# A change to a kernel

A Trainium2 kernel in raw Bass. Each change is traced through the code before it is run; then its result is given, and at the end why.

## The inputs

From the reference program:

~~~python
D_MODEL = 2048
BATCH = 1
SEQ = 256
DEPTH = 1
HEAD_DIM = 128
N_Q_HEADS = 8
N_KV_HEADS = 2
GQA_GROUP = N_Q_HEADS // N_KV_HEADS
ATTN_WIDTH = N_Q_HEADS * HEAD_DIM
KV_WIDTH = N_KV_HEADS * HEAD_DIM
WINDOW = 128
BLOCK = 128
SPAN = BLOCK + 2 * WINDOW
N_BUCKETS = 32
MAX_DISTANCE = 128
POOL_SIZES = (2, 4, 8, 16)
N_POOL_GROUPS = len(POOL_SIZES)
POOL_WIDTH = D_MODEL // 2
POOL_GROUP_WIDTH = POOL_WIDTH // N_POOL_GROUPS
SPLIT_WIDTHS = (ATTN_WIDTH, KV_WIDTH, KV_WIDTH, ATTN_WIDTH, POOL_WIDTH, POOL_WIDTH)
SPLIT_POINTS = tuple(int(s) for s in np.cumsum(SPLIT_WIDTHS)[:-1])
IN_WIDTH = int(sum(SPLIT_WIDTHS))
N_BRANCHES = 2
EPS = 1e-6
NEG_INF = -1e30
HEAD_DIM_A = 64
HQ_A = 16
HKV_A = 4
GQA_GROUP_2 = HQ_A // HKV_A
ROPE_THETA = 10000.0
H_B = 4
DK_B = D_MODEL // 2 // H_B
DV_B = D_MODEL // H_B
GK_RANK = 16
GK_NORMALIZER = 16.0
CHUNK = 64
D_FF = ((8 * D_MODEL // 3 + 255) // 256) * 256
CONV_WIDTH = 3
Q_A = HQ_A * HEAD_DIM_A
KV_A = HKV_A * HEAD_DIM_A
def setup_inputs(seed=0):
    out = dict(first_inputs(seed))
    for name, value in second_inputs(seed + 1).items():
        if name != "x":
            out[name + "_2"] = value
    return out
def setup_inputs(seed=0):
    import zlib
    import numpy as np
    out = dict(_drawn_inputs(seed))
    spreads = {}
    factors = {'rel_bias_table': 8.0,
     'pre_norm_g': 8.0,
     'post_norm_g': 8.0,
     'attn_sink': 8.0,
     'pool_scale': 8.0,
     'w_branch_attn': 4.642,
     'b_merge': 8.0,
     'mix_norm_pre_2': 5.105,
     'mix_norm_post_2': 8.0,
     'attn_sinks_2': 64.0,
     'b_gk_2': 4.331,
     'gla_norm_2': 8.0,
     'ffn_norm_pre_2': 21.434,
     'ffn_norm_post_2': 34.958,
     'conv_b_2': 21.545}
    for name, (base, spread) in spreads.items():
        noise = np.random.default_rng([zlib.crc32(name.encode()), seed]).standard_normal(out[name].shape)
        drawn = base * np.exp(spread * noise) if base else spread * noise
        out[name] = jnp.asarray(drawn.astype(out[name].dtype))
    for name, factor in factors.items():
        out[name] = (out[name] * factor).astype(out[name].dtype)
    return out
~~~

## The kernel

This version passes the check below. Parts that the changes do not touch are left out, as marked.

~~~python
from contextlib import ExitStack
import numpy as np
import concourse.bass as bass
from concourse import mybir
F32 = mybir.dt.float32
F32R = mybir.dt.float32r
I32 = mybir.dt.int32
ALU = mybir.AluOpType
ACT = mybir.ActivationFunctionType
AX = mybir.AxisListType
P = 128
T = 256
D = 2048
KT = D // P
QUAD = 4
SLAB = 2048
# ... lines 17 to 24 left out
FF = 5632
FT = FF // P
# ... lines 27 to 68 left out
class Group:
    def __init__(self, w, col, step, slabs, operand, evac, tiles=QUAD, chunks=QUAD, bank0=0, **kw):
        self.w, self.col, self.step, self.slabs, self.operand, self.evac = w, col, step, slabs, operand, evac
# ... lines 72 to 77 stand in the diff
        self.mod, self.pre, self.post = mod, pre, post
        self.slabs = sum(g.slabs for g in groups)
        self.tiles = sum(g.tiles for g in groups)
        self.list = [(g, s) for g in groups for s in range(g.slabs)]
def build(nc, A, out):
    ctx = ExitStack()
    with ctx:
        base = nc.sbuf_base + (-nc.sbuf_base) % 64
        KB = 1024
        top = [base]
        def at(name, shape, dt, off):
            return nc.alloc_sbuf_tensor_at(name, shape, dt, offset=off)
# ... lines 90 to 94 left out
        WST = at("w_stage", [P, 4, SLAB], F32, take(32 * KB))
        WH = at("w_hi", [P, 2, SLAB], F32R, take(16 * KB))
        WL = at("w_lo", [P, 2, SLAB], F32R, take(16 * KB))
        o_hl = take(32 * KB)
        HL = at("operand_main", [P, 16, 2 * T], F32R, o_hl)
        OX = at("late_rows", [P, 32, T], F32, o_hl)
        o_proj = take(60 * KB)
        PROJ = at("proj", [P, 60, T], F32, o_proj)
        o_opa = take(16 * KB)
        OPA = at("operand_attn", [P, 8, 2 * T], F32R, o_opa)
# ... lines 105 to 110 stand in the diff
        SQ = at("quad_work", [P, 2, QUAD * T], F32, o_ex)
        SC = at("scores", [P, 2, 2, T], F32, o_ex)
# ... lines 113 to 118 left out
        COL = at("columns", [P, 680], F32, take(2720))
        MODV = at("mod_cols", [P, 9 * KT], F32, take(576))
        AFF = at("affine_cols", [P, 3 * KT], F32, take(192))
        CSI = at("c_silu", [P, 2 * KT], F32, take(128))
        IDENT = at("identity", [P, P], F32, take(512))
        ONES = at("ones", [P, P], F32, take(512))
        RS = at("rstd", [P, T], F32, take(1024))
# ... lines 126 to 134 left out
        G = [psum(f"gemm{m}") for m in range(4)]
        X = [psum(f"extra{m}") for m in range(4)]
        names = {}
        def sem(name):
            if name not in names:
                names[name] = ctx.enter_context(nc.semaphore(name))
            return names[name]
# ... lines 142 to 149 stand in the diff
                   ("conv_b_2", 88), None, ("conv_w0", 88), None, ("conv_w1", 88), None, ("conv_w2", 88)]
        col, packs, at_row, at_col = {}, [[]], 0, 0
        for v in vectors:
# ... lines 153 to 161 left out
        NP = len(packs)
        pack_rows = [sum(n for _, _, n in p) for p in packs]
        ROWS = proj_tile("vector_rows", [P, NP, P], F32, 40)
# ... lines 165 to 177 left out
        gp = lambda c, w=w_in, s=512, tile=None: Group(w, c, s, 4, "main", "proj", tile=c // P if tile is None else tile)
        attn_hooks = lambda o, a: {o + s: [(f"attn{s + 1}", a)] for s in range(4)}
        attn_late = lambda o, a: {o + 3: [("attn5", a)]}
        segs = []
# ... lines 182 to 198 left out
        g2 = lambda c, t: Group(w_in2, c, 512, 4, "main", "proj", tile=t)
        segs.append(Segment("gk", 1, [Group(w_in2, 5632, 0, 4, "main", "proj", tiles=1, bank0=3, tile=59)],
                            pre=[("prep_h", 1)], post=[("gla_gate", 0)]))
# ... lines 202 to 204 left out
            segs.append(Segment(name, 2, [Group(w_in2, 1536 + 1024 * kv0, 1024, 4, "main", "proj", tile=12 + 8 * kv0, tile_step=8),
                                          Group(w_in2, 2048 + 1024 * kv0, 1024, 4, "main", "proj", tile=16 + 8 * kv0, tile_step=8)],
                                hooks={**attn_hooks(0, pair[0]), **attn_hooks(4, pair[1])},
                                late={**attn_late(0, pair[0]), **attn_late(4, pair[1])},
                                mod=mod, post=[] if kv0 else [("mod_end", 5)]))
# ... lines 210 to 220 left out
        for name, n, first in (("up_first", 1, 0), ("up", 10, 1)):
# ... lines 222 to 227 left out
        for name, n, first in (("down", 3, 0), ("down_last", 1, 3)):
            segs.append(Segment(name, n, [Group(A["w_down_2"][0], P * (4 * first + j), 512, 4, "hid", "late", tiles=1,
                                                chunks=11, bank0=j, tile=4 * first + j) for j in range(4)],
                                post=[("resid", 2)] if first else []))
        s0 = t0 = m0 = g0 = n0 = b0 = 0
        for sg in segs:
# ... lines 234 to 246 left out
        mod_b = [col["b_ada"] + 16 * p for p in range(3)] + [col["b_mod_2"] + 16 * p for p in range(6)]
        def part_csi(part):
            return 0 if part < 3 else KT
        norm_of = {("prep_h", 0): 0, ("resid", 0): 1, ("prep_h", 1): 2, ("resid", 1): 3, ("prep_h", 2): 4, ("resid", 2): 5}
        def landed(sg, i, s):
            return 16 * (MOD0_ROWS // 4 + sg.slab0 // 4 + s // 4 + 1) + i * (16 * (sg.slabs // 4))
# ... lines 253 to 261 left out
        def positive(eng, s, value):
            if isinstance(value, int):
                if value > 0:
                    eng.wait_ge(s, value)
            else:
                eng.wait_ge(s, value)
        w_landed = [sem(f"slab_landed{s}") for s in range(4)]
        m_landed = [sem(f"mod_landed{s}") for s in range(2)]
        hi_made, lo_made, slab_used = sem("hi_made"), sem("lo_made"), sem("slab_used")
        bank_done, low_ready, evac_done = sem("bank_done"), sem("low_ready"), sem("evac_done")
        mod0_rows, mod_rows = sem("mod0_rows"), sem("mod_rows")
        macc_zero, mod_summed, modv_ready = sem("macc_zero"), sem("mod_summed"), sem("modv_ready")
        op_ready = sem("operand_ready")
        op_count = {}
# ... lines 276 to 279 left out
        seg_op = {"u0": ("prep_h0", 4), "branch1": ("prep_y1", 2), "out1": ("prep_merged0", 4), "gk": ("prep_h1", 4),
# ... lines 281 to 288 left out
        av_ready, y_evac, y_hi, y_done = sem("av_ready"), sem("y_evac"), sem("y_hi"), sem("y_done")
# ... lines 290 to 305 left out
        PU = proj_tile("pool_in", [P, 2, UPW], F32, 48)
# ... lines 307 to 329 left out
        VB = proj_tile("gla_v_tokens", [P, 2, DV], F32, 8)
        ST = proj_tile("gla_state", [P, 2, DV], F32, 52)
# ... lines 332 to 341 stand in the diff
        sq_ready, sq_used, sum_ready, x3_read, rs_ready = sem("sq_ready"), sem("sq_used"), sem("sum_ready"), sem("x3_read"), sem("rs_ready")
        scaled, affine, op_hi = sem("scaled"), sem("affine"), sem("operand_hi")
        r_scaled, new_x = sem("resid_scaled"), sem("new_x")
        pool_ready, pool_mixed, pool_out = sem("pool_ready"), sem("pool_mixed"), sem("pool_out")
        sg_made, sg_used, v_t, v_copied = sem("sigmoid_made"), sem("silu_made"), sem("v_transposed"), sem("v_copied")
        z_ready, z_copied, lnz, gcum = sem("z_ready"), sem("z_copied"), sem("lnz"), sem("gcum")
        sin_arg, sin_made, swapped, roped, k_dup = sem("sin_arg"), sem("sin_made"), sem("swapped"), sem("roped"), sem("k_dup")
        conv_in, conv_mid, conv_out = sem("conv_in"), sem("conv_mid"), sem("conv_out")
        conv_sig, ffn_gated, hid_val, hid_hi, hid_done = sem("conv_sig"), sem("ffn_gated"), sem("hid_val"), sem("hid_hi"), sem("hid_done")
        out_t, out_copied = sem("out_transposed"), sem("out_copied")
        gs = {k: sem("gla_" + k) for k in ("og_in", "vf", "vt", "vb", "diff", "exps", "qe", "ke", "dec", "qin", "diff2", "exp2", "ks",
                                           "kt", "ktok", "at", "atm", "o", "su", "st", "oev", "sq", "sum", "rt", "rs",
                                           "sig", "gate", "n1", "n2", "y")}
        def tiles_done(sg, i, m=0):
            return sg.tile0 + m + 1 + i * sg.tiles
        def tile_of(g, i, m):
            return g.kw["tile"] + m + i * g.kw.get("tile_step", QUAD)
        def x_tiles(r):
# ... lines 360 to 372 stand in the diff
            def mod0(p, i, j):
                w, part = mod_w[p]
                n = 16 * p + 4 * i + j if isinstance(i, int) else i * 4 + (16 * p + j)
                if not isinstance(n, int) or n >= 4:
                    sp.wait_ge(mod0_rows, n - 3)
                src = w.rearrange("(c q) n -> c q n", q=P)[bass.ds(i * 4 + j, 1), :, part * D:(part + 1) * D]
                sp.dma_start(WST[:, j, :], src.squeeze(0)).then_inc(w_landed[j], 16)
# ... lines 380 to 384 left out
            with sp.Fori(0, 4) as i:
                for j in range(4):
                    mod0(1, i, j)
            def load_slab(sg, i, di, s):
                g, q = sg.list[s]
                n = sg.slab0 + s + di * sg.slabs + i * sg.slabs
# ... lines 391 to 397 stand in the diff
                    .then_inc(w_landed[s % 4], 16)
            def load_mod_row(sg, i, r):
                part, rows, first = sg.mod
                w, sub = mod_w[part]
                n2 = sg.mod0 + 2 * r + i * (2 * rows)
                for half in range(2):
                    positive(sp, mod_rows, n2 + (half - 1))
                    c0 = sub * D + half * (D // 2)
                    src = w.rearrange("(c q) n -> c q n", q=P)[bass.ds(i * rows + (first + r), 1), :, c0:c0 + D // 2]
                    sp.dma_start(MST[:, half, :], src.squeeze(0)).then_inc(m_landed[half], 16)
            for s in range(LEAD):
                load_slab(segs[0], 0, 0, s)
            for n, sg in enumerate(segs):
                behind = mods_behind(sg)
                def body(i, last=False):
                    for s in range(sg.slabs):
# ... lines 414 to 416 left out
                        elif not last:
                            load_slab(sg, i, 1, s3 - sg.slabs)
                        elif n + 1 < len(segs):
                            load_slab(segs[n + 1], 0, 0, s3 - sg.slabs)
                        for r in behind.get(s, ()):
                            load_mod_row(sg, i, r)
                if sg.bodies > 1:
                    repeat(sp, sg.bodies - 1, body)
# ... lines 425 to 436 stand in the diff
            pool.wait_ge(line_set, 1)
            pool.dma_start(TABX[0:32, :], A["rel_bias_table"]).then_inc(start["line_in"], 16)
            pool.wait_ge(xt_copied, 8)
            pool.dma_start(resid.rearrange("t q n -> q t n"), PROJ[:, XT0:XT0 + KT, :]).then_inc(start["x_t_stored"], 16)
# ... lines 441 to 447 left out
            pool.dma_start(WP[:, :, :, :], A["w_pool_group"][0].rearrange("g (c q) d -> q g c d", q=P))\
                .then_inc(start["pool_in"], 16)
            pool.dma_start(INVC[:, :, :].rearrange("q g n -> q (g n)"), A["k_invcnt"][0].partition_broadcast(P))\
                .then_inc(start["pool_in"], 16)
            def zero_acc(part):
                pool.wait_ge(mod_summed, part + 1)
                nc.gpsimd.memset(MACC[:, :], 0.0).then_inc(macc_zero, 1)
            def stage(what, k):
# ... lines 456 to 462 left out
                if what == "rope":
# ... lines 464 to 467 left out
                    pool.dma_start(BIAS[:, :, :].rearrange("q b n -> q (b n)"), A["k_mask2"]).then_inc(start["mask_in"], 16)
# ... lines 469 to 474 left out
            def load_resid(k):
# ... lines 476 to 479 left out
                if k == 1:
                    pool.wait_ge(start["resid_stored"], 64)
                    pool.wait_ge(merge_tiles, 32)
# ... lines 483 to 493 stand in the diff
                if sg.name in ("out1", "out2", "down"):
                    load_resid({"out1": 0, "out2": 1, "down": 2}[sg.name])
                if sg.name.startswith("merge"):
                    def body(i, sg=sg):
# ... lines 498 to 501 left out
                        for b in range(2):
                            first = 255 - P * b
# ... lines 504 to 551 left out
        def _(act):
            links = [0]
            def link(ins):
                links[0] += 1
                ins.then_inc(chain["act"], 1)
                act.wait_ge(chain["act"], links[0])
            def activate(o, i_, f, **kw):
# ... lines 559 to 565 stand in the diff
                if n == 0:
                    act.dma_start(XTOK[:, :, :], A["x"][0].rearrange("(b q) n -> q b n", q=P)).then_inc(start["x_in"], 16)
            for n in range(NP):
                c0 = sum(pack_rows[:n])
                act.wait_ge(vec_t, n + 1)
                activate(COL[:, c0:c0 + pack_rows[n]], X[n % 2][:, 0:pack_rows[n]], ACT.Copy).then_inc(vec_copied, 1)
                if n == 0:
                    act.wait_ge(vec_copied, 1)
                    activate(AFF[:, 0:2 * KT], COL[:, 0:2 * KT], ACT.Sigmoid).then_inc(c_ready, 1)
            for b in range(8):
                act.wait_ge(xt_bank, b + 1)
                activate(PROJ[:, XT0 + 2 * b:XT0 + 2 * b + 2, :], X[b % 4][:, :].rearrange("q (t n) -> q t n", t=2),
                         ACT.Copy).then_inc(xt_copied, 1)
            act.wait_ge(start["line_in"], 32)
            for h in range(HEADS1):
                positive(act, line_mm, h)
                activate(TABB[:, :], TABX[:, h:h + 1].broadcast_to([33, P]), ACT.Copy).then_inc(line_col, 1)
                act.wait_ge(line_mm, h + 1)
                if h >= 2:
# ... lines 585 to 601 stand in the diff
                bank = g.bank0 + m
                if "bias" in g.kw:
                    b = BM[:, m:m + 1]
                    activate(TMP[:, bank % 2, :], G[bank][:, T:2 * T], ACT.Identity, bias=b).then_inc(low_ready, 1)
                else:
                    activate(TMP[:, bank % 2, :], G[bank][:, T:2 * T], ACT.Copy).then_inc(low_ready, 1)
            def norm(k, ready, src, src0):
# ... lines 609 to 615 left out
                activate(RS[:, :], X[3][:, 0:T], ACT.Sqrt, bias=EPSC, scale=1.0 / D).then_inc(x3_read, 1)
            def hi_of(src, src0, j):
                activate(HL[:, 4 * j:4 * j + 4, 0:T], src[:, src0 + 4 * j:src0 + 4 * j + 4, :], ACT.Copy).then_inc(op_hi, 1)
            def stage(what, k, sg):
                if what == "prep_h":
                    src, src0 = h_source(k)
                    norm(norm_of[("prep_h", k)],
                         (lambda j: act.wait_ge(xt_copied, 8)) if k == 0 else (lambda j: act.wait_ge(new_x, 4 * (k - 1) + j + 1)),
# ... lines 624 to 630 stand in the diff
                            t = 4 * j + m
                            w_ = SQ[:, j % 2, m * T:(m + 1) * T]
                            ins = activate(w_, w_, ACT.Identity, scale=AFF[:, t:t + 1], bias=MODV[:, shift + t:shift + t + 1])
                        link(ins)
# ... lines 635 to 641 stand in the diff
                        else:
# ... lines 643 to 649 stand in the diff
                if what == "resid":
                    base, x0, o0 = x_tiles(k)
                    last = sg.tile0 + sg.tiles * sg.bodies
                    norm(norm_of[("resid", k)], lambda j: act.wait_ge(evac_done, last - 12 + 4 * j), base, o0)
# ... lines 654 to 689 left out
            def hook(name, arg, i):
# ... lines 691 to 760 left out
                if name == "gla7":
# ... lines 762 to 764 left out
                    activate(VF[:, :, :], PROJ[:, bass.ds(h * 4 + 28, 4), :], ACT.Square).then_inc(gs["sq"], 1)
                if name == "gla8":
                    h = i
                    act.wait_ge(gs["sum"], h + 1)
                    activate(RSH[:, :], X[0][:, 0:T], ACT.Sqrt, bias=EPSC, scale=1.0 / DV).then_inc(gs["rt"], 1)
# ... lines 770 to 772 left out
                    activate(VF[:, :, :], OG[:, :, :], ACT.Sigmoid).then_inc(gs["sig"], 1)
            def unit_tile(arg, i):
# ... lines 775 to 781 stand in the diff
                def body(i):
                    s = 0
                    t = sg.tile0 + i * sg.tiles
                    for e, g in enumerate(sg.groups):
                        for q in range(g.slabs):
# ... lines 787 to 806 left out
        def _(dve):
            links = [0]
            def link(ins):
                links[0] += 1
                ins.then_inc(chain["dve"], 1)
                dve.wait_ge(chain["dve"], links[0])
            tt, ts, stt = nc.vector.tensor_tensor, nc.vector.tensor_scalar, nc.vector.scalar_tensor_tensor
# ... lines 814 to 839 stand in the diff
                    dve.wait_ge(m_landed[half], 16 * (sg.mod0 // 2 + r + 1) + i * (16 * rows))
                    positive(dve, mod_rows, n2 - 1)
# ... lines 842 to 854 stand in the diff
                dve.wait_ge(rs_ready, k + 1)
            RSQ = RS[:, :].unsqueeze(1).broadcast_to([P, QUAD, T])
            def lo_of(src, src0, j, base):
# ... lines 858 to 883 stand in the diff
                    nc.vector.tensor_copy(SM[:, 29:30], SM[:, 28:29]).then_inc(pool_out, 1)
                if what == "prep_y":
                    for j in range(2 if k == 1 else 4):
                        lo_of(PROJ, 20 if k == 1 else 28, j, op_count[f"prep_y{k}"] - (2 if k == 1 else 4))
                if what == "prep_merged":
                    for j in range(4):
                        lo_of(PROJ, 0, j, op_count[f"prep_merged{k}"] - 4)
                if what == "resid":
                    base, x0, o0 = x_tiles(k)
                    gate = (2, 5, 8)[k] * KT
                    g = col[("post_norm_g", "mix_norm_post_2", "ffn_norm_post_2")[k]]
                    dve.wait_ge(modv_ready, (3, 6, 9)[k])
# ... lines 896 to 918 left out
                if what == "pool":
# ... lines 920 to 923 left out
                    src = PROJ[:, 20 + 2 * k:22 + 2 * k, :]
# ... lines 925 to 958 left out
                if what == "rope":
# ... lines 960 to 966 left out
                    c1 = 6.28125
# ... lines 968 to 991 left out
            def hook(name, arg, i):
                if name == "conv":
                    half, back, first = arg
# ... lines 995 to 998 left out
                    for tap, done in enumerate((conv_in, conv_mid, conv_out)):
                        for m in range(4):
                            c0 = b * 4 + (m + FT * half)
# ... lines 1002 to 1134 left out
            def evac(sg, i, g, e, m, t):
                dve.wait_ge(low_ready, t + 1)
                bank = g.bank0 + m
# ... lines 1138 to 1151 left out
                if g.evac in ("merge_a", "merge_b"):
# ... lines 1153 to 1155 left out
                    if g.evac == "merge_a":
                        tt(MA[:, m, :], big, low, ALU.add).then_inc(evac_done, 1)
                        dve.wait_ge(evac_done, t + 1)
                        dve.wait_ge(sig_ready, mg + 1)
                        tt(MA[:, m, :], MA[:, m, :], GL[:, 0, m, :], ALU.mult).then_inc(merge_part, 1)
                    else:
                        o = PROJ[:, bass.ds(n_loc * 4 + m, 1), :].squeeze(1)
                        tt(o, big, low, ALU.add).then_inc(evac_done, 1)
                        dve.wait_ge(evac_done, t + 1)
                        tt(o, o, GL[:, 1, m, :], ALU.mult).then_inc(merge_scaled, 1)
                        dve.wait_ge(merge_scaled, mg * 4 + (m + 1))
                        dve.wait_ge(merge_part, mg * 4 + (m + 1))
                        tt(o, o, MA[:, m, :], ALU.add).then_inc(merge_tiles, 1)
# ... lines 1169 to 1176 stand in the diff
                behind = mods_behind(sg)
                if sg.name == "gates2":
                    dve.wait_ge(y_done, 16)
                    nc.vector.memset(AT[:, :], 0.0)
                if sg.name == "up_first":
                    dve.wait_ge(start["resid_stored"], 128)
                    dve.wait_ge(op_ready, op_count["prep_h2"])
# ... lines 1184 to 1188 left out
                def body(i):
                    s = 0
                    t = sg.tile0 + i * sg.tiles
                    for e, g in enumerate(sg.groups):
# ... lines 1193 to 1201 left out
                        t = t + g.tiles
                        for h in sg.late.get(s - 1, ()):
                            hook(*h, i)
                repeat(dve, sg.bodies, body)
                for what, k in sg.post:
                    stage(what, k, sg)
# ... lines 1208 to 1215 stand in the diff
                else:
# ... lines 1217 to 1223 stand in the diff
                if b >= 4:
                    pe.wait_ge(xt_copied, b - 3)
                for c in range(4):
# ... lines 1227 to 1232 stand in the diff
                if h >= 2:
                    pe.wait_ge(line_copied, h - 1)
                mm(X[h % 2][:, :], TABB[:, :], OHOT[:, :], start=True, stop=True).then_inc(line_mm, 1)
            pe.wait_ge(line_copied, HEADS1)
            def mod_end(part):
                if part < 2:
# ... lines 1239 to 1245 stand in the diff
                if part == 6:
# ... lines 1247 to 1254 stand in the diff
                for j in range(4):
                    pe.wait_ge(sq_ready, 4 * k + j + 1)
                    for m in range(4):
                        ins = mm(X[3][:, 0:T], ONES[:, :], SQ[:, j % 2, m * T:(m + 1) * T], start=(j == 0 and m == 0),
# ... lines 1259 to 1414 left out
            for n, sg in enumerate(segs):
                for what, k in sg.pre:
                    stage(what, k, sg)
                if sg.name == "gates2":
                    pe.wait_ge(y_evac, 16)
                    pe.wait_ge(pt_copied, 16)
                    pe.wait_ge(modv_ready, 7)
                def body(i):
                    s = 0
                    t = sg.tile0 + i * sg.tiles
                    for e, g in enumerate(sg.groups):
# ... lines 1426 to 1458 stand in the diff
                        t = t + g.tiles
                        for h in sg.late.get(s - 1, ()):
                            hook(*h, i)
                repeat(pe, sg.bodies, body)
# ... lines 1463 to 1469 left out
def kernel(**inputs):
# ... lines 1471 to 1475 left out
    arrays, A = {}, {}
    for name, a in given.items():
        arrays[f"in_{name}"] = a
        A[name] = nc.dram_tensor(f"in_{name}", a.shape, mybir.dt.from_np(a.dtype), kind="ExternalInput").ap()
# ... lines 1480 to 1483 left out
~~~

## The check

Each version is built for the chip and then run in the instruction-level simulator with its race detector on. The run must end, and the outputs must be finite and agree with the reference within bounds. A version can fail by a data race, a semaphore race, a deadlock, NaN or inf, wrong values, a read of memory that it has not written, or a refusal by the build. The simulator fills memory that was never written with NaN and refuses most reads of bytes that still belong to an earlier tile.

## Change 1, to the kernel above

~~~diff
--- before.py
+++ after.py
@@ -72,6 +72,7 @@
         self.tiles, self.chunks, self.bank0, self.kw = tiles, chunks, bank0, kw
         self.cols = tiles * P
         self.size = chunks * self.cols
+        self.cut = chunks // 2 * self.cols
 class Segment:
     def __init__(self, name, bodies, groups, hooks=None, late=None, mod=None, pre=(), post=()):
         self.name, self.bodies, self.groups, self.hooks, self.late = name, bodies, groups, hooks or {}, late or {}
@@ -105,6 +106,7 @@
         o_mod = take(16 * KB)
         MST = at("mod_stage", [P, 2, D // 2], F32, o_mod)
         MACC = at("mod_acc", [P, D], F32, o_mod + 8 * KB)
+        MACC1 = at("mod_acc_scale", [P, D], F32, o_hl)
         HID = at("ffn_hidden", [P, FT, 2 * T], F32R, o_proj)
         assert FT * 2 * T * 4 <= (60 + 16 + 16 - 4) * KB
         o_ex = take(10 * KB)
@@ -142,8 +144,8 @@
         resid = nc.dram_tensor("resid", [KT, P, T], F32, kind="Internal").ap()
         gates = nc.dram_tensor("gates", [2, 48, P, T], F32, kind="Internal").ap()
         lines = nc.dram_tensor("lines", [HEADS1, P * LINE + LINE], F32, kind="Internal").ap()
-        vectors = [("c", 16), ("c_2", 16), ("b_ada", 48), ("pre_norm_g", 16), ("post_norm_g", 16), ("b_gk_2", 8),
-                   ("pool_scale", 8),
+        vectors = [("c", 16), ("c_2", 16), None, ("b_ada", 48), ("pre_norm_g", 16), ("post_norm_g", 16), ("b_gk_2", 8),
+                   ("pool_scale", 8), None,
                    ("b_mod_2", 96), ("b_merge", 32),
                    ("mix_norm_pre_2", 16), ("mix_norm_post_2", 16), ("ffn_norm_pre_2", 16), ("ffn_norm_post_2", 16),
                    ("gla_norm_2", 4), None,
@@ -332,10 +334,10 @@
         OG = proj_tile("gla_out_gate", [P, 4, T], F32, 56)
         TRI = at("tri", [P, CH], I32, o_bias)
         OT = proj_tile("out_rows", [P, 2, D], F32, 0)
-        start = {k: sem(k) for k in ("x_in", "vec0_in", "vec_in", "const_in", "line_in", "pool_in", "gk_in", "rope_in", "mask_in", "tri_in",
+        start = {k: sem(k) for k in ("x_in", "vec0_in", "vec_in", "const_in", "ident_in", "line_in", "pool_in", "gk_in", "rope_in", "mask_in", "tri_in",
                                      "x_t_stored", "lines_stored", "resid_stored", "resid_in", "out_stored")}
         chain = {k: sem(k + "_chain") for k in ("act", "dve", "pe")}
-        const_set, line_set, vec_set = sem("const_set"), sem("line_set"), sem("vec_set")
+        const_set, line_set, macc1_zero = sem("const_set"), sem("line_set"), sem("macc1_zero")
         xt_bank, xt_copied = sem("xt_bank"), sem("xt_copied")
         vec_t, vec_copied, c_ready = sem("vec_transposed"), sem("vec_copied"), sem("c_ready")
         line_col, line_mm, line_copied = sem("line_col"), sem("line_mm"), sem("line_copied")
@@ -360,13 +362,16 @@
             return (PROJ, 32, 16) if r < 2 else (OX, 16, 0)
         def h_source(k):
             return (PROJ, 16) if k == 0 else (PROJ, 32) if k == 1 else (PROJ, 32)
-        def next_first(n):
-            return segs[n + 1].list[0][0].size if n + 1 < len(segs) else 0
         def ahead(n, s):
             sg = segs[n]
             if s + 1 < sg.slabs:
-                return sg.list[s + 1][0].size
-            return next_first(n) if sg.bodies == 1 else max(sg.list[0][0].size, next_first(n))
+                g = [sg.list[s + 1][0]]
+            else:
+                g = [x.list[0][0] for x in ([sg] if sg.bodies > 1 else []) + segs[n + 1:n + 2]]
+            if not g:
+                return []
+            cut, size = max(x.cut for x in g), max(x.size for x in g)
+            return [(0, 0, cut), (1, cut, size)]
         block = ctx.enter_context(nc.Block())
         @block.sync
         def _(sp):
@@ -391,7 +396,7 @@
                 if isinstance(n, int) and n < 4:
                     sp.wait_ge(mod0_rows, 29 + n)
                 else:
-                    sp.wait_ge(lo_made, n - 3)
+                    sp.wait_ge(lo_made, n * 2 - 6)
                 src = g.w.rearrange("(c q) n -> q c n", q=P)[:, q * g.chunks:(q + 1) * g.chunks,
                                                              bass.ds(i * g.step + (di * g.step + g.col), g.cols)]
                 sp.dma_start(WST[:, s % 4, 0:g.size].rearrange("q (c n) -> q c n", c=g.chunks), src)\
@@ -425,12 +430,11 @@
                 body(sg.bodies - 1, last=True)
         @block.gpsimd
         def _(pool):
+            nc.gpsimd.memset(MACC[:, :], 0.0).then_inc(macc_zero, 1)
             nc.gpsimd.memset(ONES[:, :], 1.0).then_inc(const_set, 1)
             nc.gpsimd.memset(SM[:, :], EPS).then_inc(const_set, 1)
             nc.gpsimd.memset(TABX[:, :], NEG).then_inc(line_set, 1)
-            nc.gpsimd.memset(ROWS[:, :, :], 0.0).then_inc(vec_set, 1)
-            nc.gpsimd.memset(MACC[:, :], 0.0).then_inc(macc_zero, 1)
-            pool.dma_start(IDENT[:, :], A["k_ident"]).then_inc(start["const_in"], 16)
+            nc.gpsimd.memset(MACC1[:, :], 0.0).then_inc(macc1_zero, 1)
             pool.dma_start(SINK[:, 0:HEADS1], A["attn_sink"][0].partition_broadcast(P)).then_inc(start["const_in"], 16)
             pool.dma_start(SINK[:, HEADS1:], A["attn_sinks_2"][0].partition_broadcast(P)).then_inc(start["const_in"], 16)
             pool.dma_start(OHOT[:, :], A["k_onehot"]).then_inc(start["line_in"], 16)
@@ -483,11 +487,10 @@
                     pool.wait_ge(op_ready, op_count["prep_y2"])
                 if k == 2:
                     pool.wait_ge(start["resid_stored"], 128)
-                    pool.wait_ge(slab_used, segs[-2].slab0)
+                    pool.wait_ge(slab_used, 2 * segs[-2].slab0)
                 dst, x0, _ = x_tiles(k)
                 pool.dma_start(dst[:, x0:x0 + KT, :], resid.rearrange("t q n -> q t n")).then_inc(start["resid_in"], 16)
-            for p in range(2):
-                zero_acc(p)
+            zero_acc(1)
             for sg in segs:
                 for what, k in sg.pre:
                     stage(what, k)
@@ -559,7 +562,7 @@
                 return nc.scalar.activation(o, i_, f, **kw)
             def take_wait(c):
                 activate(SM[:, c:c + 1], EPSC, ACT.Copy)
-            act.wait_ge(vec_set, 1)
+            act.dma_start(IDENT[:, :], A["k_ident"]).then_inc(start["ident_in"], 16)
             for n, pack in enumerate(packs):
                 for name, r0, rows in pack:
                     act.dma_start(ROWS[r0:r0 + rows, n, :], vec_src(name)).then_inc(start["vec_in" if n else "vec0_in"], 16)
@@ -585,17 +588,15 @@
                     act.wait_ge(start["lines_stored"], 16 * h)
                 activate(LINEB[:, h % 2, :], X[h % 2][:, :], ACT.Copy).then_inc(line_copied, 1)
             def split_hi(sg, i, n, s):
-                size = ahead(n, s)
-                if not size:
-                    return
                 s1 = s + 1
-                act.wait_ge(w_landed[s1 % 4], landed(sg, i, s1))
-                g1 = sg.slab0 + s1 + i * sg.slabs
-                positive(act, slab_used, g1 - 1)
-                activate(WH[:, s1 % 2, 0:size], WST[:, s1 % 4, 0:size], ACT.Copy).then_inc(hi_made, 1)
+                for h, c0, c1 in ahead(n, s):
+                    if h == 0:
+                        act.wait_ge(w_landed[s1 % 4], landed(sg, i, s1))
+                    positive(act, slab_used, 2 * (sg.slab0 + s1) - 3 + h + i * (2 * sg.slabs))
+                    activate(WH[:, s1 % 2, c0:c1], WST[:, s1 % 4, c0:c1], ACT.Copy).then_inc(hi_made, 1)
             def evac_low(sg, i, g, e, m, t):
                 if m == g.tiles - 1:
-                    act.wait_ge(slab_used, sg.slab0 + sum(x.slabs for x in sg.groups[:e + 1]) + i * sg.slabs)
+                    act.wait_ge(slab_used, 2 * (sg.slab0 + sum(x.slabs for x in sg.groups[:e + 1])) + i * (2 * sg.slabs))
                 else:
                     act.wait_ge(bank_done, sg.bank_base + sum(x.tiles - 1 for x in sg.groups[:e]) + m + 1 + i * sg.banks)
                 positive(act, evac_done, t if g.bank0 == 3 and g.tiles == 1 and sg.name == "gk" else t - 1)
@@ -624,7 +625,8 @@
                          src, src0)
                     shift = (0, 3, 6)[k] * KT
                     act.wait_ge(modv_ready, (2, 5, 8)[k])
-                    positive(act, slab_used, sg.slab0)
+                    act.wait_ge(affine, k + 1)
+                    positive(act, slab_used, 2 * sg.slab0)
                     for j in range(4):
                         act.wait_ge(scaled, 4 * k + j + 1)
                         for m in range(4):
@@ -635,7 +637,7 @@
                         activate(HL[:, 4 * j:4 * j + 4, 0:T], SQ[:, j % 2, :].rearrange("q (t n) -> q t n", t=4), ACT.Copy)\
                             .then_inc(op_hi, 1)
                 if what == "prep_y":
-                    act.wait_ge(slab_used, sg.slab0)
+                    act.wait_ge(slab_used, 2 * sg.slab0)
                     for j in range(2 if k == 1 else 4):
                         if k == 1:
                             act.wait_ge(pool_out, 5)
@@ -643,7 +645,7 @@
                             act.wait_ge(gs["y"], 4 * j + 4)
                         hi_of(PROJ, 20 if k == 1 else 28, j)
                 if what == "prep_merged":
-                    act.wait_ge(slab_used, sg.slab0)
+                    act.wait_ge(slab_used, 2 * sg.slab0)
                     for j in range(4):
                         act.wait_ge(merge_tiles, 16 * k + 4 * j + 4)
                         hi_of(PROJ, 0, j)
@@ -775,7 +777,9 @@
                 return i + arg["first"] if arg["blk"] == 1 else i * 2 + arg["pair"]
             stage("prep_h", 0, segs[0])
             act.wait_ge(w_landed[0], 16 * (MOD0_ROWS // 4 + 1))
-            activate(WH[:, 0, :], WST[:, 0, :], ACT.Copy).then_inc(hi_made, 1)
+            for h in range(2):
+                c0, c1 = h * SLAB // 2, (h + 1) * SLAB // 2
+                activate(WH[:, 0, c0:c1], WST[:, 0, c0:c1], ACT.Copy).then_inc(hi_made, 1)
             for n, sg in enumerate(segs):
                 for what, k in sg.pre:
                     stage(what, k, sg)
@@ -814,26 +818,26 @@
             dve.wait_ge(c_ready, 1)
             tt(CSI[:, :], COL[:, 0:2 * KT], AFF[:, 0:2 * KT], ALU.mult).then_inc(c_ready, 1)
             def mod0(p, i, j):
+                acc = (MACC, MACC1)[p]
                 dve.wait_ge(w_landed[j], 16 * (4 * p + 1) + i * 16)
                 positive(dve, mod0_rows, 16 * p + j + i * 4)
-                stt(MACC[:, :], WST[:, j, :], CSI[:, bass.ds(i * 4 + j, 1)], MACC[:, :], ALU.mult, ALU.add)\
+                stt(acc[:, :], WST[:, j, :], CSI[:, bass.ds(i * 4 + j, 1)], acc[:, :], ALU.mult, ALU.add)\
                     .then_inc(mod0_rows, 1)
             def stage_mod_end(part):
                 dve.wait_ge(mod_summed, part + 1)
-                tt(MODV[:, part * KT:(part + 1) * KT], X[3][:, 0:KT], COL[:, mod_b[part]:mod_b[part] + KT], ALU.add)\
+                tt(MODV[:, part * KT:(part + 1) * KT], X[3][:, KT * (part == 1):KT * (part == 1) + KT], COL[:, mod_b[part]:mod_b[part] + KT], ALU.add)\
                     .then_inc(modv_ready, 1)
             dve.wait_ge(macc_zero, 1)
             dve.wait_ge(c_ready, 2)
             for p in range(2):
                 if p:
-                    dve.wait_ge(macc_zero, p + 1)
+                    dve.wait_ge(macc1_zero, 1)
                 with dve.Fori(0, 4) as i:
                     for j in range(4):
                         mod0(p, i, j)
-                stage_mod_end(p)
             def mod_row(sg, i, r):
                 part, rows, first = sg.mod
-                dve.wait_ge(macc_zero, part + 1)
+                dve.wait_ge(macc_zero, part)
                 c = part_csi(part) + first + r
                 for half in range(2):
                     n2 = sg.mod0 + 2 * r + half + i * (2 * rows)
@@ -842,13 +846,11 @@
                     acc = MACC[:, half * (D // 2):(half + 1) * (D // 2)]
                     stt(acc, MST[:, half, :], CSI[:, bass.ds(i * rows + c, 1)], acc, ALU.mult, ALU.add).then_inc(mod_rows, 1)
             def split_lo(sg, i, n, s):
-                size = ahead(n, s)
-                if not size:
-                    return
                 s1 = s + 1
-                dve.wait_ge(hi_made, sg.slab0 + s1 + 1 + i * sg.slabs)
-                tt(WL[:, s1 % 2, 0:size], WST[:, s1 % 4, 0:size], WH[:, s1 % 2, 0:size].bitcast(F32), ALU.subtract)\
-                    .then_inc(lo_made, 1)
+                for h, c0, c1 in ahead(n, s):
+                    dve.wait_ge(hi_made, 2 * (sg.slab0 + s1) + h + 1 + i * (2 * sg.slabs))
+                    tt(WL[:, s1 % 2, c0:c1], WST[:, s1 % 4, c0:c1], WH[:, s1 % 2, c0:c1].bitcast(F32), ALU.subtract)\
+                        .then_inc(lo_made, 1)
             def norm_rs(k):
                 dve.wait_ge(x3_read, k + 1)
                 nc.vector.reciprocal(RS[:, :], RS[:, :]).then_inc(rs_ready, 1)
@@ -858,26 +860,34 @@
                 dve.wait_ge(op_hi, base + j + 1)
                 tt(HL[:, 4 * j:4 * j + 4, T:2 * T], src[:, src0 + 4 * j:src0 + 4 * j + 4, :],
                    HL[:, 4 * j:4 * j + 4, 0:T].bitcast(F32), ALU.subtract).then_inc(op_ready, 1)
+            def normalize(k, j):
+                src, src0 = h_source(k)
+                tt(SQ[:, j % 2, :].rearrange("q (t n) -> q t n", t=4), src[:, src0 + 4 * j:src0 + 4 * j + 4, :],
+                   RSQ, ALU.mult).then_inc(scaled, 1)
+            def normalize_first(k):
+                norm_rs(norm_of[("prep_h", k)])
+                for j in range(2):
+                    normalize(k, j)
+            normalize_first(0)
+            for p in range(2):
+                stage_mod_end(p)
             def stage(what, k, sg):
                 if what == "prep_h":
-                    src, src0 = h_source(k)
                     base = op_count[f"prep_h{k}"] - 4
                     scale = (1, 4, 7)[k] * KT
                     g = col[("pre_norm_g", "mix_norm_pre_2", "ffn_norm_pre_2")[k]]
+                    if k:
+                        normalize_first(k)
                     dve.wait_ge(modv_ready, (2, 5, 8)[k])
-                    link(stt(AFF[:, 0:KT], MODV[:, scale:scale + KT], 1.0, COL[:, g:g + KT], ALU.add, ALU.mult))
-                    norm_rs(norm_of[("prep_h", k)])
-                    for j in range(6):
-                        if j < 4:
-                            if j >= 2:
-                                dve.wait_ge(op_ready, base + j - 1)
-                            tt(SQ[:, j % 2, :].rearrange("q (t n) -> q t n", t=4), src[:, src0 + 4 * j:src0 + 4 * j + 4, :],
-                               RSQ, ALU.mult).then_inc(scaled, 1)
-                        if 1 <= j < 5:
-                            jj = j - 1
-                            dve.wait_ge(op_hi, base + jj + 1)
-                            tt(HL[:, 4 * jj:4 * jj + 4, T:2 * T], SQ[:, jj % 2, :].rearrange("q (t n) -> q t n", t=4),
-                               HL[:, 4 * jj:4 * jj + 4, 0:T].bitcast(F32), ALU.subtract).then_inc(op_ready, 1)
+                    stt(AFF[:, 0:KT], MODV[:, scale:scale + KT], 1.0, COL[:, g:g + KT], ALU.add, ALU.mult).then_inc(affine, 1)
+                    for j in range(1, 5):
+                        jj = j - 1
+                        dve.wait_ge(op_hi, base + jj + 1)
+                        tt(HL[:, 4 * jj:4 * jj + 4, T:2 * T], SQ[:, jj % 2, :].rearrange("q (t n) -> q t n", t=4),
+                           HL[:, 4 * jj:4 * jj + 4, 0:T].bitcast(F32), ALU.subtract).then_inc(op_ready, 1)
+                        if j < 3:
+                            dve.wait_ge(op_ready, base + j)
+                            normalize(k, j + 1)
                 if what == "poolmix":
                     dve.wait_ge(sg_used, 2)
                     link(tt(PROJ[:, 20:28, :], PROJ[:, 20:28, :], PROJ[:, 28:36, :], ALU.mult))
@@ -1169,8 +1179,10 @@
                 if g.evac == "ffn":
                     tt(UP[:, m, 2:T + 2], big, low, ALU.add).then_inc(evac_done, 1)
             stage("prep_h", 0, segs[0])
-            dve.wait_ge(hi_made, 1)
-            tt(WL[:, 0, :], WST[:, 0, :], WH[:, 0, :].bitcast(F32), ALU.subtract).then_inc(lo_made, 1)
+            for h in range(2):
+                c0, c1 = h * SLAB // 2, (h + 1) * SLAB // 2
+                dve.wait_ge(hi_made, h + 1)
+                tt(WL[:, 0, c0:c1], WST[:, 0, c0:c1], WH[:, 0, c0:c1].bitcast(F32), ALU.subtract).then_inc(lo_made, 1)
             for n, sg in enumerate(segs):
                 for what, k in sg.pre:
                     stage(what, k, sg)
@@ -1208,8 +1220,7 @@
         @block.tensor
         def _(pe):
             mm = nc.tensor.matmul
-            pe.wait_ge(start["const_in"], 48)
-            pe.wait_ge(const_set, 2)
+            pe.wait_ge(start["ident_in"], 16)
             for n in range(NP):
                 if n:
                     pe.wait_ge(start["vec_in"], 16 * sum(len(p) for p in packs[1:]))
@@ -1217,7 +1228,8 @@
                     pe.wait_ge(start["vec0_in"], 16 * len(packs[0]))
                 if n >= 2:
                     pe.wait_ge(vec_copied, n - 1)
-                nc.tensor.transpose(X[n % 2][:, 0:P], ROWS[:, n, :], IDENT[:, :]).then_inc(vec_t, 1)
+                nr = pack_rows[n]
+                nc.tensor.transpose(X[n % 2][:, 0:nr], ROWS[0:nr, n, :], IDENT[0:nr, 0:nr]).then_inc(vec_t, 1)
             pe.wait_ge(start["x_in"], 16)
             pe.wait_ge(vec_copied, NP)
             for b in range(8):
@@ -1227,6 +1239,8 @@
                     t, half = 2 * b + c // 2, c % 2
                     ins = nc.tensor.transpose(X[b % 4][:, c * P:(c + 1) * P], XTOK[:, half, t * P:(t + 1) * P], IDENT[:, :])
                 ins.then_inc(xt_bank, 1)
+            pe.wait_ge(start["const_in"], 32)
+            pe.wait_ge(const_set, 2)
             pe.wait_ge(xt_copied, 8)
             for h in range(HEADS1):
                 pe.wait_ge(line_col, h + 1)
@@ -1239,7 +1253,8 @@
                     pe.wait_ge(mod0_rows, 16 * (part + 1))
                 else:
                     pe.wait_ge(mod_rows, 32 * (part - 1))
-                positive(pe, modv_ready, part)
+                if part != 1:
+                    positive(pe, modv_ready, part)
                 pe.wait_ge(x3_read, (1, 1, 1, 1, 1, 3, 3, 3, 3)[part])
                 if part == 5:
                     pe.wait_ge(pt_copied, 12)
@@ -1247,8 +1262,9 @@
                     pe.wait_ge(pt_copied, 16)
                 if part == 7:
                     pe.wait_ge(gs["oev"], 4)
+                acc = MACC1 if part == 1 else MACC
                 for t in range(KT):
-                    ins = mm(X[3][:, t:t + 1], MACC[:, t * P:(t + 1) * P], ONES[:, 0:1], start=True, stop=True)
+                    ins = mm(X[3][:, KT * (part == 1) + t:KT * (part == 1) + t + 1], acc[:, t * P:(t + 1) * P], ONES[:, 0:1], start=True, stop=True)
                 ins.then_inc(mod_summed, 1)
             def norm(k):
                 positive(pe, x3_read, k)
@@ -1426,33 +1442,36 @@
                         nk = g.slabs * g.chunks
                         X_ = {"main": HL, "attn": OPA, "hid": HID}[g.operand]
                         for q in range(g.slabs):
-                            pe.wait_ge(lo_made, sg.slab0 + s + 1 + i * sg.slabs)
-                            if g.operand == "main" and sg.name in seg_op and e < 2:
-                                name, nq = seg_op[sg.name]
-                                pe.wait_ge(op_ready, op_count[name] - nq + q + 1)
-                            if g.operand == "attn" and q == 0:
-                                pe.wait_ge(y_done, 8 if sg.name == "branch1" else 16)
-                            if g.operand == "hid" and q == 0:
-                                pe.wait_ge(hid_done, FT // 4)
-                            for m in range(g.tiles):
-                                if q == 0:
-                                    positive(pe, evac_done, t + m if sg.name == "gk" else t + (m - 3))
-                                bank = G[g.bank0 + m]
-                                for kc in range(g.chunks):
-                                    k = q * g.chunks + kc
-                                    c0 = kc * g.cols + m * P
-                                    hi = lambda **kw: mm(bank[:, :], WH[:, s % 2, c0:c0 + P], X_[:, k, :], **kw)
-                                    lo = lambda **kw: mm(bank[:, T:2 * T], WL[:, s % 2, c0:c0 + P], X_[:, k, 0:T], **kw)
-                                    if k < nk - 1:
-                                        hi(start=(k == 0), stop=False)
-                                        ins = lo(start=False, stop=False)
-                                    else:
-                                        lo(start=False, stop=False)
-                                        ins = hi(start=False, stop=True)
-                                last = m == g.tiles - 1
-                                if q == g.slabs - 1 and not last:
-                                    ins.then_inc(bank_done, 1)
-                            ins.then_inc(slab_used, 1)
+                            whole = q == g.slabs - 1 or sg.name == "gk"
+                            c = g.chunks // 2
+                            for h, kcs in [(1, range(g.chunks))] if whole else [(0, range(c)), (1, range(c, g.chunks))]:
+                                pe.wait_ge(lo_made, 2 * (sg.slab0 + s) + h + 1 + i * (2 * sg.slabs))
+                                first = kcs[0] == 0
+                                if first and g.operand == "main" and sg.name in seg_op and e < 2:
+                                    name, nq = seg_op[sg.name]
+                                    pe.wait_ge(op_ready, op_count[name] - nq + q + 1)
+                                if first and g.operand == "attn" and q == 0:
+                                    pe.wait_ge(y_done, 8 if sg.name == "branch1" else 16)
+                                if first and g.operand == "hid" and q == 0:
+                                    pe.wait_ge(hid_done, FT // 4)
+                                for m in range(g.tiles):
+                                    if first and q == 0:
+                                        positive(pe, evac_done, t + m if sg.name == "gk" else t + (m - 3))
+                                    bank = G[g.bank0 + m]
+                                    for kc in kcs:
+                                        k = q * g.chunks + kc
+                                        c0 = kc * g.cols + m * P
+                                        hi = lambda **kw: mm(bank[:, :], WH[:, s % 2, c0:c0 + P], X_[:, k, :], **kw)
+                                        lo = lambda **kw: mm(bank[:, T:2 * T], WL[:, s % 2, c0:c0 + P], X_[:, k, 0:T], **kw)
+                                        if k < nk - 1:
+                                            hi(start=(k == 0), stop=False)
+                                            ins = lo(start=False, stop=False)
+                                        else:
+                                            lo(start=False, stop=False)
+                                            ins = hi(start=False, stop=True)
+                                    if q == g.slabs - 1 and m < g.tiles - 1:
+                                        ins.then_inc(bank_done, 1)
+                                ins.then_inc(slab_used, 2 if whole else 1)
                             for h in sg.hooks.get(s, ()):
                                 hook(*h, i)
                             s += 1
~~~

### Trace

1. The diff, in order.
- `Group.cut` = `chunks // 2 * cols`.
- `MACC1`, 8 KB, at `o_hl` (bytes of `HL` and `OX`).
- `vectors` gets two `None` splits.
- `ident_in` and `macc1_zero` are new; `vec_set` goes.
- `ahead` returns two halves.
- `load_slab` waits on `lo_made` at `n * 2 - 6`.
- Pool: memsets reordered, the ROWS memset gone, one `zero_acc` left.
- `load_resid`, `evac_low` and the `prep_*` waits on `slab_used` are doubled.
- ACT: IDENT DMA, halved `split_hi`, an `affine` wait.
- DVE: `mod0` into MACC or MACC1, `stage_mod_end` from X[3] columns 0:16 or 16:32, halved `split_lo`, early `normalize_first`.
- PE: shorter transposes, later constant waits, `mod_end(1)` without its `modv_ready` wait, halved slab loop.

2. Vector packs. The first pack is now 16+16 = 32 rows and the second 48+16+16+8+8 = 96, where one pack of 128 stood. Concatenation order, and so `col`, is unchanged. The visible list gives 32, 96, 128, 68 and four of 88: eight packs. ROWS is then 8*128*4 = 4096 bytes, tiles 40 to 43, against 3584 before, which already reached into tile 43. Are unset ROWS rows read? `ROWS[0:nr, n, :]` with `IDENT[0:nr, 0:nr]` reads only the loaded rows, and ACT copies `0:pack_rows[n]`. No unset byte is read.

3. Constants. `const_in` now receives two DMAs, and PE waits for 32. IDENT has its own wait of 16. ACT's first printed need of `EPSC` is the Sqrt in `norm`, which follows PE's sums through ONES, after PE's `const_set` wait of 2. Other `const_in` waits, if any, are in omitted lines.

4. MACC counts. The first memset gives `macc_zero` 1; `zero_acc(1)` gives 2 after `mod_summed` 2. Part 2 waits for 2, part 3 for 3: right. MACC1: DVE waits `macc1_zero` 1, PE reads it after `mod0_rows` 32, and ACT writes HL only after `modv_ready` 2, behind `mod_summed` 2. The placement of other start-up tensors such as XTOK is omitted, so only these users can be ordered.

5. Slab counts. Two hi and two lo increments occur per slab. Slab 4 waits `lo_made` 2*4-6 = 2, both halves of slab 0. For slab g, half 0 waits `slab_used` 2g-3 and half 1 waits 2g-2. For g = 2 these are 1 and 2: first half, then all, of slab 0. A middle g = 10 gives 17 and 18, and slab 8 moves the count from 16 to 18. PE adds 1 per half, or 2 for a whole slab, so each slab adds 2. Because PE's matmuls complete in program order, as the Trainium skill's TensorE page says, the last increment covers the half's earlier reads.

6. Could a half-0 write exceed the part PE has released, when cuts differ? gk has cut 256 and the slabs after it 1024; gk is always `whole`, adding 2 only at the end. Entering gk, the 1024 or 256 cut lies within the old 1024 half. For down, 11 chunks give cut 5*128 = 640 and size 1408; PE splits at the same chunk 5. Entering down from printed 2048-wide slabs, the prior cut is at least as large. The printed groups are safe; some group definitions are omitted.

7. Accumulation in halves. For q < slabs-1 in the four-chunk groups other than gk, PE visits each bank for chunks 0-1, then again for 2-3. `start=(k == 0)` occurs once per bank, and the tiles are in distinct banks. The last slab is whole, so `bank_done` still follows the last matmul of its tile. `evac_low` waits for twice the slab count. These close.

8. Norm pipeline. `normalize_first` fills SQ 0 and 1 after `x3_read`, when PE has finished the squares. Then jj=0 makes `op_ready` base+1 and normalize(2) reuses slot 0; jj=1 makes base+2 and normalize(3) reuses slot 1. jj=2 and 3 only read. ACT meets `scaled` 4k+1 to 4k+4. AFF is protected by `affine` k+1 on the printed increments; no wait cycle appears.

9. The dropped `modv_ready` wait. DVE part 0:
`dve.wait_ge(mod_summed, part + 1)` then a read of `X[3][:, 0:16]`, then `modv_ready` 1. PE part 1: waits `mod0_rows` 32 and `x3_read` 1, then 16 matmuls into `X[3][:, 16:32]`. Formerly `positive(pe, modv_ready, 1)` put the DVE read before those writes. What orders them now? DVE raises `mod0_rows` to 32 in its second Fori, before `normalize_first(0)` and before the part 0 read. `x3_read` 1 comes from ACT's norm. Neither follows the read. In the other direction DVE waits only for `mod_summed` 1, which `mod_end(0)` gives. So PE may be writing while DVE reads.

10. Do disjoint columns save it? Columns 0:16 and 16:32 are bytes 0-63 and 64-127 of each partition of X[3]; its other uses span 256 fp32 columns, so both pieces lie together in one 2 KiB bank provided X[3] is one bank, as `X[h % 2][:, :]` taking a single matmul output suggests. Both accesses cover all 128 partitions. The Trainium skill's PSUM page says a TensorE write and a VectorE access in one bank and quadrant at the same time collide even on disjoint columns. Column separation protects the stored sums from overwriting, not the bank.

11. Is the overlap reachable? After `mod0_rows` 32, PE starts 16 fp32 matmuls with 128-column weights, while DVE does one reciprocal over 256 columns and two products over 1024, then reads the bank. Both windows begin at the same event and last microseconds, so overlap is plausible as well as unordered.

12. Forecast. Slab, norm and constant counters close on the printed lines. The standing fault is the unordered same-bank pair of PE `mod_end(1)` and DVE `stage_mod_end(0)` in start-up, met before any GEMM. The remaining doubt is whether the detector charges bank conflicts on disjoint columns; omitted aliases are a smaller one. A data race is expected.

Verdict before the run: it fails with a data race (chance of passing: 36 in 100).

### Result

The version failed with a data race.

~~~text
PsumBankConflict: PSUM bank conflict (core 0): DVE READ(extra3) and the earlier PE WRITE(extra3) both use PSUM bank 7, partitions 0-31, and nothing orders them: the earlier instruction is PE instruction #93 and engine DVE is only synchronized with PE instructions through #80.
Prior Instruction I-9414 :  PE Matmult out=[dt.float32@extra3_set+28:[[512, 128], [1, 1]]] in=[dt.float32@ones_73_set:[[128, 128], [1, 1]], dt.float32@mod_acc_scale_58_set+1536:[[2048, 128], [1, 128]]] start_tensor_calc=True stop_tensor_calc=True tile_size=(128, 128) tile_position=(0, 0) 
Current Instruction I-5273 : DVE TensorTensor wait:S[mod_summed]>=1 out=[dt.float32@mod_cols_69_set:[[144, 128], [1, 16]]] in=[dt.float32@extra3_set:[[512, 128], [1, 16]], dt.float32@columns_68_set+32:[[680, 128], [1, 16]]] op=AluOpType.add  update:S[modv_ready]++1
~~~

## Trying a fix

Steps 9 and 10 found it: DVE's part 0 read of `extra3`, waiting only for `mod_summed` 1, meets PE instruction #93 of `mod_end(1)` in bank 7. Waiting for `mod_summed` 2 orders the read and keeps both PE sums back to back.

~~~diff
--- before.py
+++ after.py
@@ -825,5 +825,5 @@
                     .then_inc(mod0_rows, 1)
             def stage_mod_end(part):
-                dve.wait_ge(mod_summed, part + 1)
+                dve.wait_ge(mod_summed, max(part + 1, 2))
                 tt(MODV[:, part * KT:(part + 1) * KT], X[3][:, KT * (part == 1):KT * (part == 1) + KT], COL[:, mod_b[part]:mod_b[part] + KT], ALU.add)\
                     .then_inc(modv_ready, 1)
~~~

For part 0 DVE now waits until `mod_end(1)` has finished, so both reads follow both sets of PE writes; part 1 and later keep their counts. No cycle arises: `mod_end(1)` needs `mod0_rows` 32 and `x3_read` 1, both given without either `modv_ready`, and `mod_end(2)` still waits for 2. The space is unchanged. What remains is a fault that this conflict hid, in the halved slab counts or in omitted users of `slab_used` and of the bytes under `MACC1`. Chance of passing: 82 in 100.

The patched version passed the check.

The pass confirms that waiting for `mod_summed` 2 closes the bank 7 conflict, and the check finds no second fault behind it; the patched version was not run on a chip. The patch cures the fault: some order on that bank is needed. It gives up the part 0 read while `mod_end(1)` still works, and keeps that sum free of a `modv_ready` wait. Restoring that wait in `mod_end` is another place to mend.

## Why change 1 failed

`mod_end` now skips `positive(pe, modv_ready, part)` when part is 1. That wait used to hold PE until DVE had read part 0's sums.

The deciding rule is the Trainium skill's PSUM page: TensorE and VectorE may not access one bank and quadrant at once, even at disjoint columns. By that page, overlap on a chip raises `PSUM_COLLISION` and can corrupt the read; whether the two overlap in time there was not tested.

The trace in hindsight. Steps 9 and 10 decided it, and what they conclude holds. One clause of step 10 is false: the other uses of `X[3]` do not all span 256 columns, because the start-up transposes into `X[b % 4][:, c * P:(c + 1) * P]` run over four c and fill 512 fp32 columns, a full 2 KiB. The step's conclusion stands without that clause. Recounted: packs 32, 96, 128, 68 and four of 88 give eight; 8*128*4 = 4096 bytes; half waits 1 and 2 for slab 2, 17 and 18 for slab 10; down 640 of 1408.

The first result settles the doubt over disjoint columns and confirms that `X[3]` is one bank. Step 2's pack counts, seven before and eight after, rest on the left-out packing loop, and step 6 leaves some group definitions open; the patched version passed with the halved slab counts unchanged. Step 11's overlap in time is an estimate: both DVE's early work and PE's part 1 sums also wait for `x3_read` 1.

To carry over. When a change drops a wait between two of TensorE, VectorE and ScalarE because their accesses now use different columns, check whether those columns share a PSUM bank and quadrant. If they do, the two accesses still need an order.
